# A change to a kernel

A Trainium2 kernel in raw Bass. Each change is traced through the code before it is run; then its result is given, and at the end why.

## The inputs

From the reference program:

~~~python
D_MODEL = 2048
BATCH = 1
SEQ = 256
DEPTH = 1
HEAD_DIM = 128
NSA_HEADS = 8
NSA_KV_HEADS = 2
CMP_LEN = 32
CMP_STRIDE = 16
CMP_HIDDEN = 2 * HEAD_DIM
SEL_BLOCK = 64
SEL_TOP_N = 16
NSA_WINDOW = 512
NSA_Q_CHUNK = 64
SWA_HEADS = 8
SWA_KV_HEADS = 2
SWA_WINDOW = 128
MOBA_HEADS = 8
MOBA_KV_HEADS = 2
MOBA_BLOCK = 256
MOBA_TOP_K = 3
MOBA_Q_CHUNK = 16
BAND_BLOCK = 128
N_BUCKETS = 32
BUCKET_MAX_DIST = 128
TOTAL_HEADS = NSA_HEADS + SWA_HEADS + MOBA_HEADS
N_BRANCHES = 3
MIX_WIDTH = NSA_HEADS * HEAD_DIM
D_FF = 4 * D_MODEL
RMS_EPS = 1e-6
NEG_INF = -1e30
FORCE_SCORE = 1e30
TINY = 1e-30
SPLIT_POINTS = tuple(int(v) for v in np.cumsum(SPLIT_SIZES)[:-1])
D_IN = sum(SPLIT_SIZES)
MEM_LEN = 256
EPS = 1e-6
POOL_WINDOWS = (2, 4, 8, 16)
POOL_GROUP_DIM = D_MODEL // 8
POOL_DIM = POOL_GROUP_DIM * len(POOL_WINDOWS)
HGRN_DK = 128
HGRN_DV = 128
HGRN_HEADS = D_MODEL // 256
HGRN_DIM = HGRN_HEADS * HGRN_DK
MIX_DIM = POOL_DIM + HGRN_DIM
IN_DIM = POOL_DIM + 4 * HGRN_DIM
def setup_inputs(seed=0):
    out = dict(first_inputs(seed))
    for name, value in second_inputs(seed + 1).items():
        if name != "x":
            out[name + "_2"] = value
    return out
def setup_inputs(seed=0):
    import zlib
    import numpy as np
    out = dict(_drawn_inputs(seed))
    spreads = {}
    factors = {'cmp_pos': 2.849,
     'swa_sinks': 8.0,
     'norm_mix': 7.232,
     'pool_scale_2': 3.863,
     'hgrn_norm_2': 8.0,
     'norm_xattn_2': 6.613,
     'norm_mem_2': 4.675,
     'norm_final_2': 7.973,
     'norm_mlp': 3.277,
     'norm_ffn_2': 8.0}
    for name, (base, spread) in spreads.items():
        noise = np.random.default_rng([zlib.crc32(name.encode()), seed]).standard_normal(out[name].shape)
        drawn = base * np.exp(spread * noise) if base else spread * noise
        out[name] = jnp.asarray(drawn.astype(out[name].dtype))
    for name, factor in factors.items():
        out[name] = (out[name] * factor).astype(out[name].dtype)
    return out
~~~

## The kernel

This version passes the check below. Parts that the changes do not touch are left out, as marked.

~~~python
from contextlib import ExitStack, contextmanager
import itertools
import math
import numpy as np
import concourse.bass as bass
from concourse import mybir
from concourse.alu_op_type import AluOpType as ALU
F32 = mybir.dt.float32
F32R = mybir.dt.float32r
U32 = mybir.dt.uint32
I32 = mybir.dt.int32
ACT = mybir.ActivationFunctionType
AX = mybir.AxisListType
ENG = mybir.EngineType
P = 128
D = 2048
S = 256
NH = S // P
# ... lines 19 to 30 left out
HALF = P // 2
# ... lines 32 to 42 left out
    def now(self):
        if Count.loop and Count.loop[1].get(self.name):
            it, per = Count.loop
            return it * per[self.name] + (self.n + self.used)
        return self.n + self.used
    def inc(self, instruction, by=1):
        instruction.then_inc(self.h, by)
        if Count.loop:
            assert self.name in Count.loop[1], self.name
            self.used += by
        else:
            self.n += by
        return self.now()
# ... lines 56 to 65 left out
def build(nc, a, out):
    ctx = ExitStack()
    with ctx:
        def sb(name, shape, dt=F32):
# ... lines 70 to 74 left out
        counts = []
        pe, act, dve, pool, sp = nc.tensor, nc.scalar, nc.vector, nc.gpsimd, nc.sync
# ... lines 77 to 79 left out
        X = sb("X", [P, NH, D])
        Y = sb("Y", [P, NH * D])
        IDENT = sb("IDENT", [P, P])
# ... lines 83 to 86 left out
        SMALL = sb("SMALL", [P, 512])
        FULL = sb("FULL", [P, 1], I32)
# ... lines 89 to 96 left out
        PS = ctx.enter_context(nc.psum_tensor("PS", [P, 8, 512], F32))
# ... lines 98 to 113 left out
        ld = [count(f"ld{i}") for i in range(6)]
# ... lines 115 to 118 left out
        s_act = count("s_act")
        s_dve = count("s_dve")
        s_pool = count("s_pool")
        s_pe = count("s_pe")
# ... lines 123 to 138 left out
        def A(i):
            return s_act.inc(i)
        def V(i):
            return s_dve.inc(i)
        def T(i):
            return s_pe.inc(i)
        OWN_SLOTS = 2 * RAW_SLOTS
        def stream_load(plan, beside):
            b = 0
            for passes, tiles in plan:
                def body(it, base, n=2 * len(tiles)):
                    for k, (w, index) in enumerate(tiles):
# ... lines 151 to 154 left out
                        if first - RAW_SLOTS in plain:
                            sp.wait_ge(pe_done, first - RAW_SLOTS + 2 + HL_SLOTS)
                        else:
                            sp.wait_ge(lo_done, it * n + (RAW_SLOTS + splits(first - RAW_SLOTS + 2)))
                        src = w[bass.ds(index(it), 1)].rearrange("t p n -> p (t n)")
                        sp.dma_start(RAW[:, slot:slot + 2, :].rearrange("p s n -> p (s n)"), src).then_inc(raw_in[slot // 2], 16)
# ... lines 161 to 168 left out
        def stream_experts(plan, ring):
            b = experts
            for passes, tiles in plan:
                n = 2 * len(tiles)
                assert n % WIDE_SLOTS == 0
                for it in range(passes):
                    for k, (w, index) in enumerate(tiles):
                        slot = (b - experts) % WIDE_SLOTS
                        if b - experts < RAW_SLOTS:
                            sp.wait_ge(lo_done, splits(b) + 2)
                        elif b - experts == RAW_SLOTS:
                            sp.wait_ge(pe_done, experts + HL_SLOTS)
                        elif b - experts == OWN_SLOTS:
                            sp.wait_ge(s_pe.h, state["routed"])
                        elif b - experts >= WIDE_SLOTS:
                            sp.wait_ge(lo_done, splits(b) + 2 + RAW_SLOTS - WIDE_SLOTS)
                        src = w[index(it)]
                        sp.dma_start(ring(slot, 2), src).then_inc(wide_in[slot // 2], 16)
# ... lines 187 to 196 left out
        at = {"b": 0, "stage": 0, "split_to": experts}
        ring = {"now": {"raw": lambda k: RAW[:, k, :], "in": raw_in, "slots": RAW_SLOTS, "from": 0, "hi": HI, "lo": LO, "pieces": HL_SLOTS, "lead": LEAD}}
        def split(b, it=0, per=0):
# ... lines 200 to 205 left out
            act.activation(r["hi"][:, hl, :], r["raw"](k), ACT.Copy).then_inc(hi_done, 1)
            dve.wait_ge(hi_done, it * per + (splits(b) + 1))
            dve.tensor_tensor(r["lo"][:, hl, :], r["raw"](k), r["hi"][:, hl, :].bitcast(F32), ALU.subtract).then_inc(lo_done, 1)
        class Stage:
# ... lines 210 to 217 left out
            def gemm(self, blocks, kt0, pair, cols=W512, m=P, lhs=None, hooks={}, ready=None, part=None, x=(XH, XL)):
# ... lines 219 to 222 left out
                for j in range(blocks):
# ... lines 224 to 226 left out
                    if ready is not None:
                        pe.wait_ge(s_lo.h, ready[j])
# ... lines 229 to 250 left out
        bank_free = [1, 1, 1, 1]
        def transpose_split(src, nk, kt0, gain=None, banks=(4, 5, 6, 7), j0=0, x=(XH, XL)):
            for j in range(j0, nk, 2):
                i = banks[(j // 2) % len(banks)]
                if bank_free[i - 4] is not None:
                    pe.wait_ge(s_lo.h, bank_free[i - 4])
# ... lines 257 to 281 left out
        def first_unit(gain, kt0=0, then={}, scaled=None):
            ready, marks = {}, {}
# ... lines 284 to 310 left out
        def rsqrt(out_, v, width):
            t = V(dve.reciprocal(out_, v))
            act.wait_ge(s_dve.h, t)
            t = A(act.activation(out_, out_, ACT.Sqrt))
            dve.wait_ge(s_act.h, t)
            sq = SMALL[:, 480:480 + width]
# ... lines 317 to 320 left out
            dve.tensor_scalar(sq, sq, -0.5, 1.5, ALU.mult, ALU.add)
# ... lines 322 to 324 left out
        R1ST, R2ND = SMALL[:, 468:470], SMALL[:, 470:472]
        def square_sums(src, ready=None):
            ss = SMALL[:, 464:466]
            t = V(dve.drain())
            act.wait_ge(s_dve.h, t)
            if ready:
                for e in (act, dve):
                    e.wait_ge(*ready)
            t = A(act.activation(Y3[:, 0, :], src[:, 0, :], ACT.Square, accum_out=ss[:, 0:1]))
            dve.tensor_tensor_reduce(Y3[:, 1, :], src[:, 1, :], src[:, 1, :], 1.0, 0.0, ALU.mult, ALU.add, ss[:, 1:2])
            dve.drain()
            dve.wait_ge(s_act.h, t)
# ... lines 337 to 350 stand in the diff
                ins = act.activation(o, X[:, h, cols], ACT.Square, accum_out=SUMS[:, 0, h, c:c + 1])
            A(ins)
        def factors_of_x(twice=False, for_act=True):
            n = 4 if twice else 2
            ss, v = SMALL[:, 464:464 + n], SMALL[:, 472:472 + n]
            dve.wait_ge(s_act.h, s_act.now())
            dve.tensor_reduce(ss, SMALL[:, 448:448 + 4 * n].rearrange("p (w c) -> p w c", c=4), AX.X, ALU.add)
            dve.drain()
            dve.tensor_scalar(v[:, 0:2], ss[:, 0:2], 1.0 / D, EPS, ALU.mult, ALU.add)
            dve.drain()
            if twice:
# ... lines 362 to 365 left out
                dve.tensor_scalar(v[:, 2:4], v[:, 2:4], 1.0 / D, EPS, ALU.mult, ALU.add)
                dve.drain()
            rsqrt(SMALL[:, 468:468 + n], v, n)
            if twice:
                dve.tensor_tensor(R2ND, R2ND, R1ST, ALU.mult)
            t = V(dve.drain())
            if for_act:
                act.wait_ge(s_dve.h, t)
        def pe_after_both():
            pe.wait_ge(s_dve.h, s_dve.now())
            pe.wait_ge(s_act.h, s_act.now())
        STAGE = work("stage", 0, 2048, 2)
        def store(pair, ready, slot, dst, func=ACT.Copy, r=None):
            act.wait_ge(pe_done, ready)
# ... lines 380 to 385 left out
        def add_to_x(pair, ready, cols):
            dve.wait_ge(pe_done, ready)
# ... lines 388 to 407 left out
        def fence():
            marks = [A(act.drain()), V(dve.drain()), T(pe.drain())]
            for e in (act, dve, pe):
                for s, t in zip((s_act, s_dve, s_pe), marks):
                    e.wait_ge(s.h, t)
# ... lines 413 to 418 left out
        def input_rows(c):
            t = slice(c * 512, (c + 1) * 512)
            sp.dma_start(X[:, :, t], a["x"][0].rearrange("(h p) n -> p h n", p=P)[:, :, t]).then_inc(x_in[c], 16)
        stream_load(plan[:-2], input_rows)
        for e in (act, dve, pe):
            e.wait_ge(ld[2].h, ld[2].now())
# ... lines 425 to 429 left out
        def bias_table():
            pe.wait_ge(sw[0].h, sw[0].now())
            t = T(pe.matmul(PS[0:24, 3, :], REL, OH, start=True, stop=True))
            dve.wait_ge(s_pe.h, t)
# ... lines 434 to 452 left out
        def gate_weights():
            act.wait_ge(sw[2].h, sw[2].now())
            t = A(act.activation(SWH[:, :], SW, ACT.Copy))
            dve.wait_ge(s_act.h, t)
# ... lines 457 to 475 left out
        dve.wait_ge(ld[0].h, ld[0].now())
# ... lines 477 to 489 left out
        SEL = Y[:, 4040:4072]
# ... lines 491 to 502 left out
        def compress_in(w):
            pe.wait_ge(ld[1].h, ld_c)
# ... lines 505 to 508 left out
            dve.wait_ge(s_pe.h, t)
            dve.tensor_copy(KTC, PS[:, 6 + w, :])
            dve.drain()
            dve.wait_ge(ld[4].h, ld[4].now())
# ... lines 513 to 524 left out
            xc_done[w] = V(dve.drain())
# ... lines 526 to 551 left out
        def compress_products(s, w, part):
            bank = 2 + 2 * w
# ... lines 554 to 575 left out
        def compress_T(w):
# ... lines 577 to 579 left out
            act.wait_ge(s_pe.h, T(mm))
            A(act.activation(HCT[:, :, 0:NC2], PS[:, 7, 0:64].rearrange("p (k c) -> p k c", k=2)[:, :, 0:NC2],
                             ACT.Gelu_apprx_tanh))
        def compress_out(w):
            pe.wait_ge(s_act.h, s_act.now())
            pe.wait_ge(s_dve.h, s_dve.now())
            if w == 0:
# ... lines 587 to 589 left out
                dve.wait_ge(s_pe.h, t)
                V(dve.tensor_copy(KC[:, :, 0:N_CMP], PS[:, 6, 0:NC2].rearrange("p (g c) -> p g c", g=2)))
            else:
# ... lines 593 to 597 left out
                dve.wait_ge(s_pe.h, t)
# ... lines 599 to 607 left out
        def cmp_bias():
# ... lines 609 to 615 left out
            V(dve.drain())
        def cmp_load(g):
            act.wait_ge(s_pe.h, s_pe.now())
            ld[1].inc(act.dma_start(AQ, cols_of(PROJ, 512 * g)), 16)
        def cmp_q(g):
            pe.wait_ge(ld[1].h, ld[1].now())
            pe.wait_ge(s_act.h, s_act.now())
# ... lines 623 to 627 left out
            act.wait_ge(s_pe.h, t)
            A(act.activation(CQT[:, 4 * g:4 * g + 4, :].rearrange("p i n -> p (i n)"),
                             PS[:, 4:6, :].rearrange("p a n -> p (a n)"), ACT.Copy))
        def cmp_logits():
            pe.wait_ge(s_act.h, s_act.now())
# ... lines 633 to 639 left out
            dve.wait_ge(s_pe.h, t)
# ... lines 641 to 647 left out
        def cmp_softmax():
            act.wait_ge(s_dve.h, s_dve.now())
            t = A(act.activation(CL, CL, ACT.Exp))
            dve.wait_ge(s_act.h, t)
# ... lines 652 to 708 left out
        def attend(n):
# ... lines 710 to 716 left out
            def transposes():
                if nsa:
                    pe.wait_ge(a_nsa.h, 128)
                    pe.wait_ge(s_act.h, state["ready"][0])
                    pe.wait_ge(s_dve.h, state["ready"][1])
# ... lines 722 to 735 left out
            def logits():
# ... lines 737 to 886 left out
        for it in range(2):
            s = Stage()
            for cc in range(2):
# ... lines 890 to 894 left out
                for m in range(3):
# ... lines 896 to 900 left out
                    dve.wait_ge(ld[2].h, gl)
# ... lines 902 to 910 left out
                    merged[c] = s_dve.h, V(dve.drain())
# ... lines 912 to 945 left out
        def hidden_T(t):
            pe.wait_ge(s_act.h, t)
# ... lines 948 to 952 left out
        FG = work("fg", 8192, 2048)
# ... lines 954 to 969 left out
        dve.wait_ge(ld[0].h, ld[0].now())
        s = Stage()
        gained, y_ready = {}, {}
        squares = work("squares", 0, 2048).rearrange("p (w h n) -> p w h n", w=2, h=2)
# ... lines 974 to 996 left out
        def mem_T(j):
            if j == 0:
                pe.wait_ge(ld[1].h, ld[1].now())
# ... lines 1000 to 1042 left out
        def pool_mean(c):
# ... lines 1044 to 1050 left out
            pe.wait_ge(s_act.h, s_act.now())
            for h in range(NH):
                mm = pe.matmul(PS[:, 4 + c % 2, 0:S], PU[:, h, c * P:(c + 1) * P], BAND[:, c // 2, h, :], start=h == 0, stop=h == 1)
            act.wait_ge(s_pe.h, T(mm))
            A(act.activation(PP[:, c, :], PS[:, 4 + c % 2, 0:S], ACT.Copy))
        def pool_mix(c):
            pe.wait_ge(s_act.h, s_act.now())
# ... lines 1058 to 1063 left out
            dve.wait_ge(m_mixH.h, m_mixH.inc(act.activation(XH[:, 16 + c, :], PS[:, 6 + c % 2, 0:S], ACT.Copy, scale=PSC[:, c:c + 1])))
# ... lines 1065 to 1069 left out
        def first_load():
            act.wait_ge(s_pe.h, pool_read)
# ... lines 1072 to 1096 left out
        V(dve.drain())
        levels = [32, 16, 8, 4, 2, 1, 0, 64, 128]
        q_gates = ld[1].now()
        for g in range(2):
            q_ps, f_ps = (PS[:, b:b + 2, :].rearrange("p a n -> p (a n)") for b in (4, 6))
            def loads():
                act.wait_ge(s_pe.h, s_pe.now())
# ... lines 1104 to 1106 left out
            def transposes():
                pe.wait_ge(ld[1].h, q_gates if g == 0 else ld[1].now())
# ... lines 1109 to 1116 left out
                act.wait_ge(s_pe.h, T(mm))
# ... lines 1118 to 1120 left out
            def forget():
                dve.wait_ge(s_act.h, s_act.now())
# ... lines 1123 to 1130 left out
            def log_sum():
                act.wait_ge(s_dve.h, s_dve.now())
                dve.wait_ge(s_act.h, A(act.activation(EE[0], AA, ACT.Ln)))
# ... lines 1134 to 1139 left out
                V(dve.drain())
            def blocks_of(H, *v):
                return [x.rearrange("p (b n) -> p b n", n=2 * H) for x in v]
            def exponents(n):
# ... lines 1144 to 1154 left out
                dve.wait_ge(s_pe.h, s_pe.now())
                dve.tensor_tensor(ev_[:, :, H:2 * H], av[:, :, H:2 * H], ref, ALU.subtract)
                act.wait_ge(s_dve.h, V(dve.tensor_tensor(ev_[:, :, 0:H], ref, av[:, :, 0:H], ALU.subtract)))
                A(act.activation(e, e, ACT.Exp))
            exp_done = {}
            def factors(n):
# ... lines 1161 to 1164 left out
                dve.wait_ge(s_act.h, exp_done[n])
# ... lines 1166 to 1185 left out
            def masked(n):
                H = levels[n]
                b = 4 if n % 2 == 0 else 6
                dve.wait_ge(s_pe.h, exp_done[n, "p"])
# ... lines 1190 to 1198 left out
            def out_products():
                pe.wait_ge(s_dve.h, s_dve.now())
                pe.wait_ge(ld[1].h, ld[1].now())
# ... lines 1202 to 1208 left out
            def out_squares():
                act.wait_ge(s_pe.h, s_pe.now())
                A(act.activation(EE[1], PS[:, 4:6, :].rearrange("p a n -> p (a n)"), ACT.Square))
                act.wait_ge(ld[2].h, ld[2].now())
                A(act.activation(EE[0], qff, ACT.Sigmoid))
            def out_norm():
                dve.wait_ge(s_act.h, s_act.now())
                dve.wait_ge(ld[2].h, ld[2].now())
# ... lines 1217 to 1220 left out
            def out_gate():
# ... lines 1222 to 1227 left out
                V(dve.drain())
# ... lines 1229 to 1288 left out
        def cross(u):
            def query(pair, ready):
                act.wait_ge(pe_done, ready)
# ... lines 1292 to 1349 left out
            def result():
                pe.wait_ge(m_head.h, u + 1)
                bank_free[:] = [s_lo.now()] * 4
# ... lines 1353 to 1361 left out
                add_to_x(c % 2, s.gemm(2, 16 + 4 * u, c % 2, hooks=hk), slice(c * 512, (c + 1) * 512))
                if after:
                    after(c)
            s.end()
# ... lines 1366 to 1371 stand in the diff
            ld[0].inc(act.dma_start(TRI, a["tri"]), 16)
            ld[0].inc(act.dma_start(IOTA, a["iota"][0].partition_broadcast(P)), 16)
            dve.wait_ge(s_tp.h, s_tp.now())
            dve.memset(ONES, 1.0)
# ... lines 1376 to 1378 left out
        m_tlo = Count(ctx, nc, "m_tlo", 0)
        x_final, x_T, pe_read = {}, {}, {}
        def router_weights():
            dve.wait_ge(sw[2].h, sw[2].now())
            w = SW[:, 0:DK * 20].rearrange("p (k n) -> p k n", n=20)
            t = V(dve.tensor_tensor(w, w, GAIN[:, 5, :].unsqueeze(2).to_broadcast([P, DK, 20]), ALU.mult))
# ... lines 1385 to 1390 stand in the diff
            x_T[c] = transpose_split(X, 4 * c + 4, 16, banks=(4, 5), j0=4 * c)
        def router_part(c):
            if c == 0:
                pe.wait_ge(m_router.h, 1)
# ... lines 1395 to 1403 left out
        def token_hi(c):
            t = slice(c * 512, (c + 1) * 512)
            act.wait_ge(*x_final[c])
            m_thi.inc(act.activation(HTOK[0][:, :, t], X[:, :, t], ACT.Copy))
        def token_lo(c):
            t = slice(c * 512, (c + 1) * 512)
            dve.wait_ge(m_thi.h, c + 1)
            m_tlo.inc(dve.tensor_tensor(HTOK[1][:, :, t], X[:, :, t], HTOK[0][:, :, t].bitcast(F32), ALU.subtract))
        def routed_T(c):
# ... lines 1413 to 1415 left out
            column_sums(c, squares=SQUARES)
# ... lines 1417 to 1419 left out
        def finish_chunk(c):
            x_final[c] = ev[c % 2].h, ev[c % 2].now()
        result = None
        for u in range(heads):
# ... lines 1424 to 1429 left out
            extra = dict(hooks={**hooks, **({0: result} if result else {})})
# ... lines 1431 to 1434 left out
        bank_free[:] = [s_lo.now()] * 4
        queries_read = at["b"] - 24 + HL_SLOTS
        act.wait_ge(pe_done, queries_read)
        parts = {}
        for c in range(3):
# ... lines 1440 to 1457 stand in the diff
            act.wait_ge(x.h, x.now())
        all_stored()
        work_memory.close()
        upper_memory.close()
        WIDE = sb("WIDE", [P, WIDE_SLOTS, BLK])
        def ring_at(slot, n=1):
            first = (slot + RAW_SLOTS) % WIDE_SLOTS
            return WIDE[:, first:first + n, :].rearrange("p s n -> p (s n)")
# ... lines 1466 to 1517 stand in the diff
            t = A(act.activation(WB, WB, ACT.Exp))
            dve.wait_ge(s_act.h, t)
            dve.tensor_reduce(PG, E4, AX.X, ALU.add)
            dve.tensor_scalar(T1, WB, 1.0, None, ALU.add)
            dve.drain()
            dve.reciprocal(PG, PG)
            dve.reciprocal(T1, T1)
# ... lines 1525 to 1554 stand in the diff
        GT = ROUNDED[:, 0:512].rearrange("p (x n) -> p x n", x=2)
        G2 = ROUNDED[:, 512:1024].rearrange("p (h n) -> p h n", h=2)
        YH, YL = (ROUNDED[:, c:c + 1024].rearrange("p (b n) -> p b n", b=2) for c in (1024, 2048))
        SIG, HID, HIDT = (Y[:, c:c + 512] for c in (0, 512, 1024))
        G1 = Y[:, 1536:1792].rearrange("p (h n) -> p h n", h=2)
        CW = SMALL[:, 288:290]
        m_rs = Count(ctx, nc, "m_rs", 0)
        m_rsC = Count(ctx, nc, "m_rsC", 0)
        m_pick = Count(ctx, nc, "m_pick", 0)
        m_gath = Count(ctx, nc, "m_gath", 0)
        m_slots = Count(ctx, nc, "m_slots", 0)
# ... lines 1566 to 1575 left out
        m_add = Count(ctx, nc, "m_add", 0)
        def pick(g):
            if g:
                dve.wait_ge(m_gath.h, m_gath.now())
            for h in range(NH):
# ... lines 1581 to 1587 stand in the diff
            if u == 1:
                pe.wait_ge(m_rowsC.h, m_rowsC.now())
                pe.wait_ge(m_rsC.h, g + 1)
            if u >= 2:
                pe.wait_ge(m_slots.h, 4 * g + u - 1)
# ... lines 1593 to 1598 stand in the diff
                    for h in range(NH):
# ... lines 1600 to 1619 stand in the diff
            for x in range(2):
                for h in range(NH):
                    ins = dve.tensor_scalar(G1[:, h, x * HALF:(x + 1) * HALF], IOTA[:, 0:HALF],
                                            SLOT[:, h, 2 * p + x:2 * p + x + 1], None, ALU.is_equal)
            m_rows.inc(ins)
        def rows_T(p):
            pe.wait_ge(m_rows.h, m_rows.now())
            pe.wait_ge(m_slots.h, m_slots.now())
# ... lines 1628 to 1631 left out
            for h in range(NH):
                pe.transpose(PS[:, 7, h * P:(h + 1) * P], G1[:, h, :], IDENT[:, :])
            for h in range(NH):
                mm = pe.matmul(PS[:, 7, 256:258], G1[:, h, :], COMB[:, h, 2 * p:2 * p + 2], start=h == 0, stop=h == 1)
# ... lines 1636 to 1639 left out
            act.activation(GT[:, p % 2, :], PS[:, 7, 0:256], ACT.Copy)
            act.activation(CW[0:HALF, p % 2:p % 2 + 1], PS[0:HALF, 7, 256:257], ACT.Copy)
            m_rowsC.inc(act.activation(CW[HALF:P, p % 2:p % 2 + 1], PS[HALF:P, 7, 257:258], ACT.Copy))
# ... lines 1643 to 1648 left out
        def two_products(b, bank, lhs, first, last):
            w = [tile_pair(b, 0), tile_pair(b, 1)]
            for q in range(4):
                for x in range(2):
                    mm = pe.matmul(PS[x * HALF:(x + 1) * HALF, bank, :], lhs(q, x), w[x][:, q, :],
# ... lines 1654 to 1658 left out
        def expert_pair(p):
            g, base = p // 2, experts + 48 * p
            def slots(t):
                return lambda q, x: XS[:, 4 * t + q, (2 * (p % 2) + x) * HALF:(2 * (p % 2) + x + 1) * HALF]
            rows(p)
            if p % 2 and g < 3:
                pick(g + 1)
            if p:
                pe.wait_ge(m_hid.h, m_hid.now())
            for m in range(2):
# ... lines 1669 to 1675 stand in the diff
                    two_products(base + 16 * m + 4 * t, m, slots(t), t == 0, t == 3)
                    if p and m == 0 and t == 0:
                        scatter(4 * p - 1)
                    if m == 0 and t == 3:
                        if p == 0:
# ... lines 1681 to 1696 left out
            pe.wait_ge(m_slots.h, m_slots.now())
            for k in range(4):
                mm = pe.transpose(PS[:, 6, k * P:(k + 1) * P], HID[:, k * P:(k + 1) * P], IDENT[:, :])
# ... lines 1700 to 1702 left out
            for c in range(4):
# ... lines 1704 to 1711 left out
                dve.wait_ge(m_yh.h, m_yh.inc(act.activation(yh, ps, ACT.Copy, scale=cw)))
# ... lines 1713 to 1718 left out
        def last_columns(c):
            column_sums(c)
            if c == 0:
                dve.wait_ge(ld[3].h, ld[3].now())
            else:
                t = slice((c - 1) * 512, c * 512)
                dve.wait_ge(s_act.h, squared[c - 1])
                dve.tensor_tensor(X[:, :, t], X[:, :, t], FG[:, t].unsqueeze(1).to_broadcast([P, 2, 512]), ALU.mult)
            squared[c] = s_act.now()
        squared = {}
        def scatter(n, after=None):
# ... lines 1730 to 1732 left out
            if n == 0:
                pe.wait_ge(m_slots.h, 4)
# ... lines 1735 to 1737 left out
                for part, y in enumerate((YH, YL)):
                    mm = pe.matmul(PS[:, 4 + h, :], GT[:, p % 2, h * P:(h + 1) * P], y[:, c % 2, :], start=part == 0, stop=part == 1)
            dve.wait_ge(m_out.h, m_out.inc(mm))
            x = X[:, :, c * 512:(c + 1) * 512]
            m_add.inc(dve.tensor_tensor(x, PS[:, 4:6, :], x, ALU.add))
# ... lines 1743 to 1749 stand in the diff
            factors_of_x()
            for c in (0, 3, 1, 2):
                t = slice(c * 512, (c + 1) * 512)
                for h in range(NH):
                    o, r = X[:, h, t], R1ST[:, h:h + 1]
                    if c < 2:
                        ins = act.activation(o, o, ACT.Copy, scale=r)
                    elif c == 2:
                        ins = dve.tensor_scalar(o, o, r, None, ALU.mult)
                    else:
                        ins = dve.scalar_tensor_tensor(out=o, in0=o, scalar=r, in1=FG[:, t], op0=ALU.mult, op1=ALU.mult)
                if c < 2:
                    sp.wait_ge(s_act.h, A(ins))
                else:
                    sp.wait_ge(s_dve.h, V(ins))
                st[0].inc(sp.dma_start(out[0, :, t].rearrange("(h p) n -> p h n", p=P), X[:, :, t]), 16)
        pair_memory.close()
        with ExitStack() as dense_memory:
            HB = Y[:, 0:1024].rearrange("p (h n) -> p h n", h=2)
            SG = Y[:, 1024:2048]
            HIDDEN = tuple(dense_memory.enter_context(nc.sbuf_tensor(n, [P, 8, S], F32R)) for n in ("HIDDEN_H", "HIDDEN_L"))
            HI2, LO2 = (dense_memory.enter_context(nc.sbuf_tensor(n, [P, 2, BLK], F32R)) for n in ("HI2", "LO2"))
            def expert_hidden(e, gate, up):
# ... lines 1773 to 1775 left out
                dve.wait_ge(s_act.h, t)
# ... lines 1777 to 1785 left out
                return V(dve.drain())
            def expert_T(t, kt0):
                pe.wait_ge(s_dve.h, t)
                bank_free[0] = bank_free[1] = s_lo.now()
# ... lines 1790 to 1802 left out
                    add_to_x(c % 2, s.gemm(4, 0, c % 2, x=HIDDEN), slice(c * 512, (c + 1) * 512))
            with nc.Else():
                for c in counts:
                    c.n = at_branch[0][c.name]
# ... lines 1807 to 1816 stand in the diff
                    hooks[j]()
                pe.wait_ge(s_lo.h, ready[7])
                weights()
                with loop(N_EXP // 2 - 1, {"ev0": 3, "ev1": 3, "ev2": 1, "ev3": 1, "s_act": 2, "s_dve": 2, "s_tp": 4, "s_hi": 4, "s_lo": 4}) as it:
# ... lines 1821 to 1826 left out
                fence()
                for c in range(4):
                    column_sums(c)
                fence()
                factors_of_x()
                dve.wait_ge(ld[3].h, ld[3].now())
                for q in range(4):
                    c = slice(q * 512, (q + 1) * 512)
                    for h in range(NH):
                        ins = dve.scalar_tensor_tensor(out=X[:, h, c], in0=X[:, h, c], scalar=R1ST[:, h:h + 1], in1=FG[:, c],
                                                       op0=ALU.mult, op1=ALU.mult)
                    act.wait_ge(s_dve.h, V(ins))
                    st[0].inc(act.dma_start(out[0, :, c].rearrange("(h p) n -> p h n", p=P), X[:, :, c]), 16)
# ... lines 1840 to 1842 left out
def make_plan(a):
# ... lines 1844 to 1875 left out
    for passes, first in ((N_EXP // 2 - 1, 0), (1, N_EXP // 2 - 1)):
        pair = []
        for w, j, x in itertools.product(("w_gate_2", "w_up_2", "w_down_2"), range(4), range(2)):
            pair.append((a[w], lambda it, j=j, x=x, first=first: (it + first) * 8 + (4 * x + j)))
        plan.append((passes, pair))
    return plan
def constants():
    dist = np.arange(512) - 256
    n = np.maximum(dist, 0)
    ratio = np.log(np.maximum(n, 1).astype(np.float32) / np.float32(16)) / np.float32(math.log(128 / 16))
    large = np.minimum(16 + (ratio * 16).astype(np.int32), 31)
    bucket = np.where(n < 16, n, large)
    onehot = np.zeros((34, 512), np.float32)
    onehot[bucket, np.arange(512)] = 1.0
    onehot[:32, dist < 0] = 0.0
    onehot[32] = dist < 0
    onehot[33] = dist >= 128
    onehot = np.ascontiguousarray(onehot[:, ::-1])
    maskrows = np.zeros((2, 24), np.float32)
    maskrows[0] = NEG
    maskrows[1, 8:16] = NEG
    t, s = np.arange(S)[None, :], np.arange(S)[:, None]
    band = np.stack([((t - s >= 0) & (t - s < w)) / np.minimum(t + 1, w) - (t == s) for w in (2, 4, 8, 16)]).astype(np.float32)
    q, k = np.arange(P)[None, :], np.arange(P)[:, None]
    levels = [(q // (2 * h) == k // (2 * h)) & (k % (2 * h) < h) & (q % (2 * h) >= h) for h in (64, 32, 16, 8, 4, 2, 1)]
# ... lines 1901 to 1907 stand in the diff
def tiled(w, rows=W512, cols=W512):
    w = np.asarray(w)
    w = w.reshape(-1, w.shape[-2] // rows, rows // P, P, w.shape[-1] // cols, cols)
    return w.transpose(0, 4, 1, 3, 2, 5).reshape(-1, P, rows // P * cols)
# ... lines 1912 to 1915 left out
LAYOUT["cmp_pos"] = lambda v: np.asarray(v)[0].transpose(0, 2, 1)
def kernel(**inputs):
# ... lines 1918 to 1921 left out
    inputs["xattn_wkv"] = np.concatenate([np.asarray(inputs.pop(n))[0] for n in ("xattn_wk_2", "xattn_wv_2")], axis=1)
    w_in = np.asarray(inputs["w_in"])[0]
    inputs["w_in_gates"] = w_in[:, 2560:2584]
    inputs["w_in"] = np.concatenate([w_in[:, :2560], w_in[:, 2584:]], axis=1)
    inputs["gains"] = np.concatenate([by_feature(inputs.pop(g)) for g in (
        "norm_mix", "norm_mlp", "norm_mix_2", "norm_xattn_2", "norm_mem_2", "norm_ffn_2")], axis=1)
    for name, value in {**inputs, **constants()}.items():
        v = np.ascontiguousarray(LAYOUT.get(name, np.asarray)(value))
# ... lines 1930 to 1935 left out
~~~

## The check

Each version is built for the chip and then run in the instruction-level simulator with its race detector on. The run must end, and the outputs must be finite and agree with the reference within bounds. A version can fail by a data race, a semaphore race, a deadlock, NaN or inf, wrong values, a read of memory that it has not written, or a refusal by the build. The simulator fills memory that was never written with NaN and refuses most reads of bytes that still belong to an earlier tile.

## Change 1, to the kernel above

~~~diff
--- before.py
+++ after.py
@@ -337,14 +337,18 @@
             rstd(ss, R1ST, SMALL[:, 466:468], D, 2)
             act.wait_ge(s_dve.h, V(dve.drain()))
         SUMS = SMALL[:, 448:464].rearrange("p (w h c) -> p w h c", w=2, h=2)
-        def column_sums(c, squares=None):
+        def column_sums(c, squares=None, ready=None):
             cols = slice(c * 512, (c + 1) * 512)
-            t = V(dve.drain())
+            if ready is None:
+                t = V(dve.drain())
             if c == 0:
                 act.activation(SMALL[:, 500:501], IDENT[:, 0:1], ACT.Sqrt)
             if c == 0 and squares is None:
                 act.wait_ge(s_lo.h, s_lo.now())
-            act.wait_ge(s_dve.h, t)
+            if ready is None:
+                act.wait_ge(s_dve.h, t)
+            else:
+                act.wait_ge(*ready)
             act.drain()
             for h in range(NH):
                 o = PS[:, 6 + h, :] if squares is None else squares[:, h, :]
@@ -1366,6 +1370,7 @@
         TRI, ONES, IOTA = (Y[:, c:c + P] for c in (2304, 2432, 2560))
         SQUARES = Y[:, 0:1024].rearrange("p (h n) -> p h n", h=2)
         RANK = SMALL[:, 40:44]
+        RESET = Y[:, 2688:2720]
         def routing_tables():
             act.wait_ge(s_tp.h, s_tp.now())
             ld[0].inc(act.dma_start(RANK, a["rank"][0].partition_broadcast(P)), 16)
@@ -1385,6 +1390,8 @@
             act.wait_ge(s_dve.h, t)
             t = A(act.activation(SWH[:, 0:DK * 20], SW[:, 0:DK * 20], ACT.Copy))
             dve.wait_ge(s_act.h, t)
+            dve.wait_ge(ld[0].h, ld[0].now())
+            dve.tensor_scalar(RESET.rearrange("p (g n) -> p g n", n=4), RANK.unsqueeze(1).to_broadcast([P, 8, 4]), 3.5, None, ALU.is_lt)
             m_router.inc(dve.tensor_tensor(SWL[:, 0:DK * 20], SW[:, 0:DK * 20], SWH[:, 0:DK * 20].bitcast(F32), ALU.subtract))
         def rows_T_of_x(c):
             pe.wait_ge(*x_final[c])
@@ -1440,18 +1447,24 @@
             parts[2 * c + 2] = lambda c=c: routed_T(c)
             parts[2 * c + 3] = lambda c=c: chunk_router(c)
         add_head(3, parts, finish_chunk)
+        def keep_on(n):
+            for _ in range(n):
+                pe.matmul(PS[:, 0, 0:P], IDENT[:, :], IDENT[:, :], start=True, stop=True)
         rows_T_of_x(3)
-        token_lo(2)
-        column_sums(3, squares=SQUARES)
+        column_sums(3, squares=SQUARES, ready=x_final[3])
         factors_of_x(for_act=False)
+        keep_on(6)
         mm = router_part(3)
         state["routed"] = T(mm)
         act.wait_ge(s_pe.h, state["routed"])
         LOGT = SMALL[0:20, 192:448]
-        pe.wait_ge(s_act.h, A(act.activation(LOGT, PS[0:20, 7, 0:S], ACT.Copy)))
+        logits_out = A(act.activation(LOGT, PS[0:20, 7, 0:S], ACT.Copy))
+        keep_on(3)
+        pe.wait_ge(s_act.h, logits_out)
         for h in range(NH):
             mm = pe.transpose(PS[:, 7, h * 20:(h + 1) * 20], LOGT[:, h * P:(h + 1) * P], IDENT[0:20, 0:20])
         logits_T = T(mm)
+        keep_on(14)
         token_hi(3)
         bank_free[:] = [s_lo.now()] * 4
         for x in (s_act, s_dve, s_pe):
@@ -1466,52 +1479,64 @@
         FG = sb("FINAL", [P, 2048])[:, :]
         stream_experts(plan[-2:], ring_at)
         COMB = GATE[:, :, 0:16]
-        LGT = SMALL[:, 0:40].rearrange("p (h n) -> p h n", h=2)
-        OHG = SMALL[:, 56:64].rearrange("p (h n) -> p h n", h=2)
-        E4 = SMALL[:, 64:72].rearrange("p (h n) -> p h n", h=2)
+        GROUPS, E4, OHG, CG = (SMALL[:, c:c + 8].rearrange("p (h n) -> p h n", h=2) for c in (0, 64, 56, 24))
+        BEST1, BEST2 = SMALL[:, 8:16], SMALL[:, 16:24]
         T1, T2, PG, WB, TG, R1 = (SMALL[:, 72 + 2 * i:74 + 2 * i] for i in range(6))
-        SEL, O1, O2, CHOSEN = (SMALL[:, c:c + 32].rearrange("p (h n) -> p h n", h=2) for c in (192, 224, 256, 128))
+        SEL, SEL2, O1, O2, COUNT, OG1, OG2, CHOSEN = (SMALL[:, c:c + 32] for c in (192, 224, 256, 292, 324, 356, 388, 128))
         SLOT = SMALL[:, 160:192].rearrange("p (h n) -> p h n", h=2)
         dve.wait_ge(ld[0].h, ld[0].now())
         pe.wait_ge(ld[0].h, ld[0].now())
         dve.wait_ge(s_pe.h, logits_T)
-        dve.tensor_tensor(LGT, PS[:, 7, 0:40].rearrange("p (h n) -> p h n", h=2), R1ST.unsqueeze(2).to_broadcast([P, 2, 20]), ALU.mult)
+        logits = PS[:, 7, 0:40].rearrange("p (h n) -> p h n", h=2)
+        def by_half(v):
+            return v.rearrange("p (h n) -> p h n", h=2)
+        def by_group(v):
+            return v.rearrange("p (g n) -> p g n", n=4)
+        def wide(v, n):
+            return v.unsqueeze(2).to_broadcast([P, v.shape[1], n])
+        groups = OHG.rearrange("p h n -> p (h n)")
+        group_counts = CG.rearrange("p h n -> p (h n)")
+        dve.tensor_tensor(by_half(SEL), logits[:, :, 4:20], wide(R1ST, 16), ALU.mult)
+        dve.tensor_tensor(GROUPS, logits[:, :, 0:4], wide(R1ST, 4), ALU.mult)
         dve.drain()
-        def wide(v, n):
-            return v.unsqueeze(2).to_broadcast([P, 2, n])
-        def first_max(x, top, onehot, n):
-            rank = RANK.unsqueeze(1).to_broadcast([P, n // 2, 4])
-            by4 = onehot.rearrange("p h (j k) -> p (h j) k", k=4)
-            dve.tensor_reduce(top, x, AX.X, ALU.max)
-            dve.drain()
-            dve.tensor_tensor(onehot, x, wide(top, n), ALU.is_equal)
-            dve.drain()
-            dve.tensor_tensor(by4, by4, rank, ALU.mult)
-            dve.drain()
-            dve.tensor_reduce(R1, onehot, AX.X, ALU.max)
-            dve.drain()
-            dve.tensor_tensor(onehot, onehot, wide(R1, n), ALU.is_equal)
-            dve.drain()
-        grp = LGT[:, :, 0:4]
-        first_max(grp, TG, OHG, 4)
-        dve.tensor_scalar(E4, OHG, 1e38, -1e38, ALU.mult, ALU.add)
+        dve.tensor_reduce(BEST1, by_group(SEL), AX.X, ALU.max)
+        dve.tensor_reduce(TG, GROUPS, AX.X, ALU.max)
         dve.drain()
-        for h in range(NH):
-            dve.tensor_tensor(SEL[:, h, :].rearrange("p (j k) -> p j k", k=4), LGT[:, h, 4:20].rearrange("p (j k) -> p j k", k=4),
-                              E4[:, h, :].unsqueeze(2).to_broadcast([P, 4, 4]), ALU.add)
+        dve.tensor_tensor(by_group(O1), by_group(SEL), wide(BEST1, 4), ALU.is_equal)
+        dve.tensor_tensor(OHG, GROUPS, wide(TG, 4), ALU.is_equal)
         dve.drain()
-        first_max(SEL, T1, O1, 16)
-        dve.scalar_tensor_tensor(out=SEL, in0=O1, scalar=-3e38, in1=SEL, op0=ALU.mult, op1=ALU.add)
+        dve.tensor_tensor_scan(COUNT, RESET, O1, 0.0, ALU.mult, ALU.add)
+        dve.tensor_tensor_scan(group_counts, RESET[:, 0:8], groups, 0.0, ALU.mult, ALU.add)
         dve.drain()
-        first_max(SEL, T2, O2, 16)
-        chosen = V(dve.tensor_tensor(CHOSEN, O1, O2, ALU.add))
-        token_lo(3)
+        dve.scalar_tensor_tensor(out=O1, in0=COUNT, scalar=1.0, in1=O1, op0=ALU.is_equal, op1=ALU.mult)
+        dve.scalar_tensor_tensor(out=groups, in0=group_counts, scalar=1.0, in1=groups, op0=ALU.is_equal, op1=ALU.mult)
+        dve.drain()
+        dve.scalar_tensor_tensor(out=SEL2, in0=O1, scalar=-3e38, in1=SEL, op0=ALU.mult, op1=ALU.add)
+        dve.tensor_tensor(by_group(OG1), by_group(O1), wide(groups, 4), ALU.mult)
+        dve.drain()
+        dve.tensor_reduce(BEST2, by_group(SEL2), AX.X, ALU.max)
+        dve.drain()
+        dve.tensor_tensor(by_group(O2), by_group(SEL2), wide(BEST2, 4), ALU.is_equal)
+        dve.drain()
+        dve.tensor_tensor_scan(COUNT, RESET, O2, 0.0, ALU.mult, ALU.add)
+        dve.tensor_tensor(by_group(OG2), by_group(O2), wide(groups, 4), ALU.mult)
+        dve.drain()
+        dve.scalar_tensor_tensor(out=OG2, in0=COUNT, scalar=1.0, in1=OG2, op0=ALU.is_equal, op1=ALU.mult)
+        dve.drain()
+        chosen = V(dve.tensor_tensor(CHOSEN, OG1, OG2, ALU.add))
         RB, RR = Y[:, 1792:2048], Y[:, 2048:2304].rearrange("p (h n) -> p h n", h=2)
         for h in range(NH):
-            dve.tensor_scalar(RR[:, h, :], ONES, R1ST[:, h:h + 1], None, ALU.mult)
+            ins = dve.tensor_scalar(RR[:, h, :], ONES, R1ST[:, h:h + 1], None, ALU.mult)
+        factors_spread = V(ins)
         def weights():
             dve.drain()
-            dve.tensor_tensor(E4, grp, wide(TG, 4), ALU.subtract)
+            dve.tensor_tensor(BEST1, BEST1, groups, ALU.mult)
+            dve.tensor_tensor(BEST2, BEST2, groups, ALU.mult)
+            dve.drain()
+            dve.tensor_reduce(T1, by_half(BEST1), AX.X, ALU.add)
+            dve.tensor_reduce(T2, by_half(BEST2), AX.X, ALU.add)
+            dve.drain()
+            dve.tensor_tensor(E4, GROUPS, wide(TG, 4), ALU.subtract)
             t = V(dve.tensor_tensor(WB, T2, T1, ALU.subtract))
             act.wait_ge(s_dve.h, t)
             A(act.activation(E4, E4, ACT.Exp))
@@ -1525,30 +1550,22 @@
             dve.drain()
             dve.tensor_tensor(T2, WB, T1, ALU.mult)
             dve.drain()
-            dve.tensor_tensor(O1, O1, wide(T1, 16), ALU.mult)
-            dve.tensor_tensor(O2, O2, wide(T2, 16), ALU.mult)
-            dve.drain()
-            dve.tensor_tensor(O1, O1, O2, ALU.add)
-            dve.drain()
-            dve.tensor_tensor(COMB, O1, wide(PG, 16), ALU.mult)
+            dve.tensor_tensor(by_half(OG1), by_half(OG1), wide(T1, 16), ALU.mult)
+            dve.tensor_tensor(by_half(OG2), by_half(OG2), wide(T2, 16), ALU.mult)
+            dve.drain()
+            dve.tensor_tensor(OG1, OG1, OG2, ALU.add)
+            dve.drain()
+            dve.tensor_tensor(COMB, by_half(OG1), wide(PG, 16), ALU.mult)
             V(dve.drain())
         pe.wait_ge(s_dve.h, chosen)
-        pe.matmul(PS[:, 6, 0:32], TRI, CHOSEN.rearrange("p h n -> p (h n)"), start=True, stop=False)
-        pe.matmul(PS[:, 6, 16:32], ONES, CHOSEN[:, 0, :], start=False, stop=True)
-        pe.matmul(PS[:, 6, 32:48], ONES, CHOSEN[:, 0, :], start=True, stop=False)
-        t = T(pe.matmul(PS[:, 6, 32:48], ONES, CHOSEN[:, 1, :], start=False, stop=True))
-        dve.wait_ge(s_pe.h, t)
-        dve.tensor_tensor(SLOT, PS[:, 6, 0:32].rearrange("p (h n) -> p h n", h=2), CHOSEN, ALU.mult)
-        dve.tensor_reduce(R1[:, 0:1], PS[:, 6, 32:48], AX.X, ALU.max)
+        pe.matmul(PS[:, 6, 0:32], TRI, CHOSEN, start=True, stop=False)
+        numbered = T(pe.matmul(PS[:, 6, 16:32], ONES, CHOSEN[:, 0:16], start=False, stop=True))
+        pe.matmul(PS[:, 1, 0:16], ONES, CHOSEN[:, 0:16], start=True, stop=False)
+        counted = T(pe.matmul(PS[:, 1, 0:16], ONES, CHOSEN[:, 16:32], start=False, stop=True))
+        keep_on(5)
+        dve.wait_ge(s_pe.h, numbered)
+        dve.tensor_tensor(SLOT, PS[:, 6, 0:32].rearrange("p (h n) -> p h n", h=2), by_half(CHOSEN), ALU.mult)
         dve.drain()
-        dve.tensor_scalar(SLOT, SLOT, -1.0, None, ALU.add)
-        dve.tensor_scalar(FULL[:, :], R1[:, 0:1], HALF + 0.5, None, ALU.is_gt)
-        fence()
-        for e in (pool, sp):
-            e.wait_ge(s_dve.h, s_dve.now())
-        ld[3].inc(act.dma_start(FG, a["norm_final_2"].partition_broadcast(P)), 16)
-        full = nc.values_load(FULL[0:1, 0:1], min_val=0, max_val=1)
-        at_branch = {c.name: c.n for c in counts}, dict(at), list(bank_free)
         pair_memory = ExitStack()
         XS = pair_memory.enter_context(nc.sbuf_tensor("XS", [P, DK, 256], F32))
         ROUNDED = pair_memory.enter_context(nc.sbuf_tensor("ROUNDED", [P, 3072], F32R))
@@ -1581,7 +1598,7 @@
                 ins = dve.tensor_tensor(G2[:, h, :].rearrange("p (x n) -> p x n", x=4), IOTA[:, 0:HALF].unsqueeze(1).to_broadcast([P, 4, HALF]),
                                         SLOT[:, h, 4 * g:4 * g + 4].unsqueeze(2).to_broadcast([P, 4, HALF]), ALU.is_equal)
             m_pick.inc(ins)
-        def gather(g, u):
+        def gather_products(g, u):
             bank = 6 if u % 2 else (0 if g else 4)
             if u == 0:
                 pe.wait_ge(m_pick.h, g + 1)
@@ -1593,6 +1610,7 @@
             if g == 0:
                 pe.wait_ge(m_thi.h, u + 1)
                 pe.wait_ge(m_tlo.h, u + 1)
+            marks = []
             for k in range(4):
                 kt = 4 * u + k
                 for part in range(2):
@@ -1600,20 +1618,51 @@
                         mm = pe.matmul(PS[:, bank + k // 2, (k % 2) * 256:(k % 2) * 256 + 256],
                                        HTOK[part][:, h, kt * P:(kt + 1) * P], G2[:, h, :],
                                        start=part + h == 0, stop=part + h == 2)
-            gathered = m_gath.inc(mm)
-            if u == 0:
-                for h in range(NH):
-                    mm = pe.matmul(PS[:, 6, 0:256], RR[:, h, :], G2[:, h, :].bitcast(F32), start=h == 0, stop=h == 1)
-                act.wait_ge(m_rs.h, m_rs.inc(mm))
-                if g:
-                    act.wait_ge(m_slots.h, 4 * g)
-                m_rsC.inc(act.activation(RB, PS[:, 6, 0:256], ACT.Copy))
-                dve.wait_ge(m_rsC.h, g + 1)
-            dve.wait_ge(m_gath.h, gathered)
+                if k % 2:
+                    marks.append(m_gath.inc(mm))
+            return bank, marks
+        def norms_gathered(g):
+            pe.wait_ge(m_pick.h, g + 1)
+            pe.wait_ge(s_dve.h, factors_spread)
+            if g:
+                pe.wait_ge(m_slots.h, 4 * g)
+            for h in range(NH):
+                mm = pe.matmul(PS[:, 6, 0:256], RR[:, h, :], G2[:, h, :].bitcast(F32), start=h == 0, stop=h == 1)
+            m_rs.inc(mm)
+        def norms_out(g):
+            act.wait_ge(m_rs.h, g + 1)
+            if g:
+                act.wait_ge(m_slots.h, 4 * g)
+            m_rsC.inc(act.activation(RB, PS[:, 6, 0:256], ACT.Copy))
+            dve.wait_ge(m_rsC.h, g + 1)
+        def slots_out(g, u, bank, marks):
             for k in range(4):
+                if k % 2 == 0:
+                    dve.wait_ge(m_gath.h, marks[k // 2])
                 ins = dve.scalar_tensor_tensor(out=XS[:, 4 * u + k, :], in0=PS[:, bank + k // 2, (k % 2) * 256:(k % 2) * 256 + 256],
                                                scalar=GAIN[:, 5, 4 * u + k:4 * u + k + 1], in1=RB, op0=ALU.mult, op1=ALU.mult)
             m_slots.inc(ins)
+        def gather(g, u):
+            if u == 0:
+                norms_gathered(g)
+                norms_out(g)
+            slots_out(g, u, *gather_products(g, u))
+        pick(0)
+        dve.wait_ge(s_pe.h, counted)
+        dve.tensor_reduce(R1[:, 0:1], PS[:, 1, 0:16], AX.X, ALU.max)
+        dve.drain()
+        dve.tensor_scalar(FULL[:, :], R1[:, 0:1], HALF + 0.5, None, ALU.is_gt)
+        full_known = V(dve.drain())
+        token_lo(3)
+        norms_gathered(0)
+        gathered = gather_products(0, 0)
+        act.wait_ge(s_dve.h, full_known)
+        pe.wait_ge(s_dve.h, full_known)
+        for e in (pool, sp):
+            e.wait_ge(s_dve.h, full_known)
+        ld[3].inc(act.dma_start(FG, a["norm_final_2"].partition_broadcast(P)), 16)
+        full = nc.values_load(FULL[0:1, 0:1], min_val=0, max_val=1)
+        at_branch = {c.name: c.n for c in counts}, dict(at), list(bank_free)
         def rows(p):
             if p:
                 dve.wait_ge(m_rowsT.h, m_rowsT.now())
@@ -1669,7 +1718,8 @@
                 for t in range(4):
                     if p == 0 and m == 0:
                         if t == 0:
-                            gather(0, 0)
+                            norms_out(0)
+                            slots_out(0, 0, *gathered)
                         if t < 3:
                             gather(0, t + 1)
                     pe.wait_ge(m_slots.h, 4 * g + (max(t, 2) if p and m == 0 else t) + 1)
@@ -1743,7 +1793,6 @@
             if after:
                 after(c)
         with nc.If(full == 0):
-            pick(0)
             for p in range(N_EXP // 2):
                 expert_pair(p)
             scatter(2 * N_EXP - 1, last_columns)
@@ -1807,10 +1856,9 @@
                 bank_free[:] = at_branch[2]
                 at["split_to"] = total
                 ring["now"] = {"raw": ring_at, "in": wide_in, "slots": WIDE_SLOTS, "from": experts, "hi": HI2, "lo": LO2, "pieces": 2, "lead": 1}
+                fence()
                 for b in range(1):
                     split(experts + b)
-                for e in (act, dve):
-                    e.wait_ge(m_tlo.h, m_tlo.now())
                 lead, hooks, ready = first_unit(GAIN[:, 5, :], 0, scaled=(X, R1ST))
                 lead()
                 for j in range(4):
@@ -1901,7 +1949,7 @@
     levels = np.stack(levels + [q == k]).astype(np.float32)
     return {"ident": np.eye(P, dtype=np.float32), "onehot": onehot, "maskrows": maskrows, "band": band,
             "levels": levels, "rank": np.array([[4, 3, 2, 1]], np.float32),
-            "tri": (k <= q).astype(np.float32), "iota": np.arange(P, dtype=np.float32)[None]}
+            "tri": (k <= q).astype(np.float32), "iota": np.arange(1, P + 1, dtype=np.float32)[None]}
 def by_feature(v):
     v = np.asarray(v)
     return v.reshape(-1, P).T
~~~

### Trace

1. Hunks in order.
- `column_sums` gains `ready`; with it the DVE drain mark is skipped and ACT waits on the given pair.
- `RESET = Y[:, 2688:2720]` is new; `router_weights` writes it from `RANK`.
- The tail of the last head: `token_lo(2)` goes, `column_sums(3, ..., ready=x_final[3])` is used, and `keep_on` writes PS bank 0.
- The router selection is rewritten with scans over SMALL 0:32, 56:72 and 192:420.
- `weights` uses `BEST1`, `BEST2`, `OG1`, `OG2`.
- Counting moves to PS bank 1; the `-1.0` on `SLOT`, the `fence()` and the early `FULL` go.
- `gather` splits into `gather_products`, `norms_gathered`, `norms_out`, `slots_out`; `pick(0)` and the first products move before the If, and `token_lo(3)`, already before it, now stands after `pick(0)`.
- The Else branch gets `fence()` in place of a wait on `m_tlo`. `iota` now starts at 1.

2. `column_sums(3)`: does ACT still see X ready? `act.wait_ge(*ready)` uses `x_final[3]`, set in `finish_chunk` from `ev[1]` after the add into chunk 3. X chunk 3 is therefore written. SUMS slots for c = 3 are ACT's own output, and `factors_of_x` waits `s_act.now()`. SQUARES is written only by ACT here, behind `act.drain()`. The step finds nothing wrong.

3. `keep_on` on bank 0: could DVE still be reading it? Chunk 2 used pair 0 and chunk 3 pair 1. `rows_T_of_x(3)` puts `pe.wait_ge(*x_final[3])` before `keep_on(6)`, and DVE is strict FIFO, so its chunk 2 read precedes. The exact banks of a pair are in left-out lines. The next users of bank 0 in program order are PE products. No conflict shows.

4. `RESET`: `dve.wait_ge(ld[0].h, ld[0].now())` covers RANK if `routing_tables` was called earlier; the call sites are left out. RANK is 4,3,2,1, so `is_lt 3.5` gives 0,1,1,1. Columns 2688:2720 start where IOTA (2560 to 2688) ends, so the tables do not overlap.

5. SMALL ranges: SEL 192, SEL2 224, O1 256 to 288, CW 288 to 290, O2 292, COUNT 324, OG1 356, OG2 388 to 420. They are disjoint, and SUMS begins at 448. LOGT (192:448) is read by PE until `logits_T`, and `dve.wait_ge(s_pe.h, logits_T)` stands before the first SEL write. GROUPS 0, BEST1 8, BEST2 16, CG 24 and RANK 40 are also disjoint.

6. Selection by hand: with RESET 0,1,1,1 the scan restarts per group of four, so COUNT is 1 from the first maximum to the next. `COUNT == 1` times O1 leaves the first maximum only. SEL2 lowers it by 3e38, and BEST2, O2 and its COUNT repeat that. OG1 and OG2 are masked by the chosen group. OG2 is O2 times groups, then times `COUNT == 1`. CHOSEN has two ones per token. Drains separate each producer from its reader. In `weights`, BEST1 times groups summed over four gives the chosen top. This selection is sound.

7. Slots: TRI gives inclusive ranks from 1, and the unchosen give 0 after the product with CHOSEN. IOTA runs from 1, so 0 matches nothing and rank 1 matches the first column. This agrees with the old -1 and 0 base.

8. Bank 1 and bank 6: `counted` is waited on before DVE reads bank 1, and PE waits `full_known` before any later bank 1 product in `two_products`. `norms_gathered(0)` waits `m_pick` 1, which DVE raises after reading bank 6 into SLOT. RR is covered by `factors_spread`. Both are ordered.

9. `gathered = gather_products(0, 0)`: it waits `m_thi >= 1` and `m_tlo >= 1`. For u = 0 the low half of chunk 0 is enough. `marks` holds two values and `slots_out` waits both. This call completes.

10. Now the removed `token_lo(2)`. Who writes `HTOK[1][:, :, 1024:1536]`? `token_lo(c)` is the only printed writer and the only printed increment of `m_tlo`, one per call. The old printed calls are `token_lo(2)` and `token_lo(3)`. Calls for 0 and 1 must be in the left-out lines around `routed_T`, whose pattern (transposes, previous chunk's low half, sums) the old tail mirrored. The diff adds no other `token_lo(2)`; only `token_lo(3)` is re-placed. The lines 1413 to 1415 and 1417 to 1419 are unchanged and left out, so a second hidden call for chunk 2 cannot be excluded, but the old code would then have done it twice.

11. The count by hand: token_lo(0) makes 1, token_lo(1) makes 2, `token_lo(3)` makes 3. In the pair branch at p = 0, m = 0: `gather(0, 1)` waits 2 and passes. `gather(0, 2)` waits `m_tlo >= 3`, which token_lo(3) satisfies, and then reads the chunk 2 low half, which was not refreshed. `gather(0, 3)` has `pe.wait_ge(m_tlo.h, 4)`, and no increment is left. PE stops there; DVE then waits `m_gath` for its `slots_out`, and ACT and SP follow.

12. Would the stale read in `gather(0, 2)` fail before that? HTOK's definition is left out. Each half is 2 x 2048, the size of 16 feature tiles of 256, the router transposes use `kt0` 16, and ACT waits `queries_read` before token writes. This suggests HTOK lies over tiles 0 to 15 of XH and XL, which were written earlier. The read would then return finite stale values and raise nothing by itself. If HTOK were fresh memory, it would be a read of unwritten bytes.

13. Does the branch matter? `full == 0` holds when no expert has over 64 of 256 tokens; with two of 16 experts per token the mean is 32, so the pair branch is likely. In Else no wait on `m_tlo` remains and the `fence()` orders the engines, so there the loss would go unseen.

14. Removed `fence()` before the If: G2 in ROUNDED lies over closed work memory. DVE has waited `numbered`, behind PE's waits on `s_act` and `chosen`, so the old readers named in print are done. Nothing earlier than step 11 is found.

15. Ranking: the missing fourth increment of `m_tlo` stops PE at `gather(0, 3)` on every schedule of the pair branch. The stale read just before it is probably silent. The forecast is a hang, with an unwritten read as the lesser possibility.

Verdict before the run: it deadlocks (chance of passing: 10 in 100).

### Result

The version deadlocked.

~~~text
DeadlockException: Deadlock detected!
simulate(): machine quiescent with 50 timeline(s) still parked — deadlock:
  core 0 I-13408: parked on SemWait { wait: SyncWait { sync_type: semaphore, id: 117, ant_name: Some("lo_done"), wait_mode: sem_ge_imm, wait_value: Some(778), wait_reg: None }, receive_overhead_ns: 0 }
  core 0 I-13946: parked on SemWait { wait: SyncWait { sync_type: semaphore, id: 187, ant_name: Some("m_tlo"), wait_mode: sem_ge_imm, wait_value: Some(4), wait_reg: None }, receive_overhead_ns: 29 }
~~~

## Trying a fix

Steps 10 and 11 found this. `I-13946` is PE's `m_tlo` wait for 4 in `gather_products(0, 3)`, one increment short. `I-13408`, on `lo_done` 778, is likely a dependent load wait. Repair: restore `token_lo(2)` at its proven place, before `column_sums(3, ...)`, keeping `ready`.

~~~diff
--- before.py
+++ after.py
@@ -1452,4 +1452,5 @@
                 pe.matmul(PS[:, 0, 0:P], IDENT[:, :], IDENT[:, :], start=True, stop=True)
         rows_T_of_x(3)
+        token_lo(2)
         column_sums(3, squares=SQUARES, ready=x_final[3])
         factors_of_x(for_act=False)
~~~

The restored call writes the chunk 2 low half and raises `m_tlo` to 3, so `token_lo(3)` supplies 4 and `gather(0, 3)` can proceed. Its own `m_thi` wait was satisfied at this place before. ACT no longer waits behind it, but it touches neither `SQUARES` nor X chunk 3. No memory is added. A race or wrong value in the later gather, slot or weight code may still have been hidden by the stop, which leaves moderate risk. Chance of passing: 77 in 100.

The patched version passed the check.

The patched version passed, so the check found no later fault behind the stop on the path that the run took; it was not run on a chip. The patch cures the fault. It gives up one deletion: the chunk 2 subtraction again stands on DVE ahead of `factors_of_x`, while ACT keeps its shorter wait through `ready`. That `lo_done` belongs to a load wait stays likely. The wait for 4 stands only in the pair branch, and the patch does not touch what `full` is computed from, so with the same inputs the patched run took that branch too. The pass therefore says nothing of the Else branch and its new `fence()`.

## Why change 1 failed

The deciding rule is one increment per `token_lo` call against the wait `pe.wait_ge(m_tlo.h, u + 1)`. It comes from the code. Before the change, the printed `token_lo(2)` after `rows_T_of_x(3)` supplied the third increment, so a count of 3 also meant that the chunk 2 low half was written. A chip would hang too: its engines synchronise through semaphores, and the debugging page of the Trainium skill lists an unsatisfiable wait as a cause of hangs.

The trace in hindsight. The forecast was right, and steps 10 and 11 decided it. The result settles the doubt of step 10, since a hidden second call for chunk 2 would have let the count reach 4. It also settles step 13, since the pair branch ran, and it shows that the run got past the stale read of step 12. The overlay of HTOK on XH and XL in step 12 and that of ROUNDED in step 14 remain guesses. Steps 3 and 4 also lean on left-out lines. The stale read is absent from the patched version, where the third increment is that of `token_lo(2)` itself.

To carry over. When a change moves or deletes one of several calls that each raise a semaphore once, recount all the remaining increments against the largest wait, and check that each smaller count still stands for the data that its waiter reads.
